# A change to a kernel

A Trainium2 kernel in raw Bass. Each change is traced through the code before it is run; then its result is given, and at the end why.

## The inputs

From the reference program:

~~~python
D_MODEL = 1024
BATCH = 1
SEQ = 512
DEPTH = 1
NORM_EPS = 1e-6
N_MOD = 6
RW_HEADS = 8
RW_HEAD_DIM = 64
RW_WIDTH = RW_HEADS * RW_HEAD_DIM
RW_DECAY_LORA = 64
RW_AAA_LORA = 64
RW_GATE_LORA = 128
RW_GN_EPS = 64e-5
RW_COLS = 3 * RW_WIDTH + RW_DECAY_LORA + RW_AAA_LORA + RW_GATE_LORA
NSA_HEADS = 8
NSA_KV_GROUPS = 2
NSA_HPG = NSA_HEADS // NSA_KV_GROUPS
NSA_HEAD_DIM = 64
NSA_WIDTH = NSA_HEADS * NSA_HEAD_DIM
NSA_KV_WIDTH = NSA_KV_GROUPS * NSA_HEAD_DIM
NSA_N_BRANCH = 3
NSA_COLS = NSA_WIDTH + 6 * NSA_KV_WIDTH + NSA_N_BRANCH * NSA_HEADS
CMP_LEN = 32
CMP_STRIDE = 16
CMP_RATIO = CMP_LEN // CMP_STRIDE
CMP_HIDDEN = 256
SEL_BLK = 64
SEL_RATIO = SEL_BLK // CMP_STRIDE
SEL_TOPN = 16
WINDOW = 512
Q_BLK = 128
ROPE_THETA = 10000.0
MASK_NEG = -1e30
SEL_FORCE = 1e9
N_BRANCHES = 2
MERGE_COLS = N_BRANCHES * D_MODEL
IN_COLS = RW_COLS + NSA_COLS + MERGE_COLS
N_EXPERT_GROUPS = 4
EXPERTS_PER_GROUP = 8
N_EXPERTS = N_EXPERT_GROUPS * EXPERTS_PER_GROUP
~~~

The reference program's inputs, by name, type and shape:

~~~text
x: float32 [1, 512, 1024]
c: float32 [1, 1024]
w_ada: float32 [1, 1024, 6144]
b_ada: float32 [1, 6144]
norm_mix_g: float32 [1, 1024]
w_in: float32 [1, 1024, 5144]
rwkv_mu: float32 [1, 1792]
rwkv_w0: float32 [1, 512]
rwkv_w2: float32 [1, 64, 512]
rwkv_a0: float32 [1, 512]
rwkv_a2: float32 [1, 64, 512]
rwkv_g2: float32 [1, 128, 512]
rwkv_kk: float32 [1, 512]
rwkv_ka: float32 [1, 512]
rwkv_rk: float32 [1, 8, 64]
rwkv_ln_w: float32 [1, 512]
rwkv_ln_b: float32 [1, 512]
cmp_pe_k: float32 [1, 32, 64]
cmp_w1_k: float32 [1, 2048, 256]
cmp_w2_k: float32 [1, 256, 64]
cmp_pe_v: float32 [1, 32, 64]
cmp_w1_v: float32 [1, 2048, 256]
cmp_w2_v: float32 [1, 256, 64]
p_rwkv: float32 [1, 512, 1024]
p_nsa: float32 [1, 512, 1024]
w_out: float32 [1, 1024, 1024]
norm_ffn_g: float32 [1, 1024]
w_router_grp: float32 [1, 1024, 4]
b_router_grp: float32 [1, 4]
w_router_exp: float32 [1, 1024, 32]
b_router_exp: float32 [1, 32]
moe_w_gate: float32 [1, 32, 1024, 512]
moe_w_up: float32 [1, 32, 1024, 512]
moe_w_down: float32 [1, 32, 512, 1024]
norm_final_g: float32 [1024]
~~~

## The kernel

This version passes the check below. Parts that the changes do not touch are left out, as marked.

~~~python
from contextlib import ExitStack
import numpy as np
import concourse.bass as bass
from concourse import mybir
P = 128
D = 1024
T = 512
NT = T // P
KD = D // P
RW = 512
HEADS = 8
HD = 64
# ... lines 13 to 19 left out
E = 32
# ... lines 21 to 24 left out
NPAIR = E // 2
# ... lines 26 to 41 left out
def constants():
# ... lines 43 to 79 left out
    at, cols, n, common = {}, [], 0, 0
# ... lines 81 to 127 left out
def build(nc, A, out):
# ... lines 129 to 141 left out
    with ExitStack() as top:
        stage_sems = []
        def sem(name):
            stage_sems.append(nc.alloc_semaphore(name))
            return stage_sems[-1]
# ... lines 147 to 161 left out
        ps = top.enter_context(nc.psum_tensor("ps", [P, 8, 512], F32))
# ... lines 163 to 173 left out
        s_const, s_const2 = sem("s_const"), sem("s_const2")
        s_part = [[sem(f"s_part{n}_{m}") for m in range(len(units[n][1]))] for n in range(FRONT)]
# ... lines 176 to 182 left out
        def give_back(eng, name):
            eng.sem_inc(unit_free[where[index[name]]], 1)
# ... lines 185 to 198 left out
        class Chain:
            def __init__(self, eng, s):
                self.eng, self.s, self.n = eng, s, 0
            def __call__(self, ins):
                self.n += 1
                ins.then_inc(self.s, 1)
                self.eng.wait_ge(self.s, self.n)
# ... lines 206 to 272 left out
        s_c, s_h, s_small = sem("s_c"), sem("s_h"), sem("s_small")
        s_csig, s_dve, s_bf, s_par, s_parT = sem("s_csig"), sem("s_dve"), sem("s_bf"), sem("s_par"), sem("s_parT")
        s_acc, s_modp, s_mod, s_zp, s_ze, s_zbz, s_shift = (sem(f"s_{x}") for x in
            "acc modp mod zp ze zbz shift".split())
        c_ld, c_pe, c_kc, c_blk, c_g1, c_th, c_h, c_kT, c_dve, c_v0 = (
            sem(f"c_{n}") for n in "ld pe kc blk g1 th h kT dve v0".split())
        c_fill = sem("c_fill")
        s_gd = [sem(f"s_gd{n}") for n in range(2)]
        (w_ld, w_th, w_kk, w_sq, w_ss, w_lp, w_e, w_rk, w_use, w_b, w_A, w_rn, w_pool, w_job,
         w_jobA, w_jobD) = (
            sem(f"w_{n}") for n in "ld th kk sq ss lp e rk use b A rn pool job jobA jobD".split())
        junk1 = ps[:, 6:8, :].rearrange("p b n -> p (b n)")
        s_bz, s_bias = sem("s_bz"), sem("s_bias")
        s_gst, s_gld, s_x0, s_x, s_xst = (sem(f"s_{n}") for n in "gst gld x0 x xst".split())
        s_ak, s_pk, s_csil = sem("s_ak"), sem("s_pk"), sem("s_csil")
# ... lines 288 to 291 left out
        s_u3, s_wa, s_wz, s_rb = (sem(f"s_{n}") for n in "u3 wa wz rb".split())
        x_sq, x_ms, x_rt, x_rs, x_sc, x_T, x_ev, s_u1 = (sem(f"x_{n}") for n in "sq ms rt rs sc T ev u1".split())
# ... lines 294 to 327 left out
        with nc.Block() as block:
            @block.sync
            def _(sp):
# ... lines 331 to 345 left out
                for m, rows in enumerate((inv, invT)):
                    for k in range(P // SUB):
                        r = slice(SUB * k, SUB * k + SUB)
                        sp.dma_start(inv_dram[m, r, :].rearrange("t (h c) -> h t c", c=SUB), rows[r, :, :]).then_inc(s_xst, 16)
# ... lines 350 to 352 left out
            def _(pool):
# ... lines 354 to 422 left out
                for n in range(2):
# ... lines 424 to 431 left out
                    pool.sem_inc(c_blk, 1)
                pool.wait_ge(c_ld, 96)
            @block.scalar
            def _(act):
# ... lines 436 to 451 left out
                for n in range(2 * NT):
                    i, b = n // 2, n % 2
                    act.wait_ge(x_T, n + 1)
                    act.activation(uT[:, 4 * b:4 * b + 4, P * i:P * i + P],
                                   ps[:, n % 4, :].rearrange("p (k t) -> p k t", k=4), ACT.Copy).then_inc(x_ev, 1)
                act.wait_ge(s_parT, 1)
                act.activation(par[:, :], ps[:, 6, 0:34], ACT.Copy).then_inc(s_mod, 1)
                nshift = 0
                for n, (kind, _, i, _) in enumerate(ztiles):
# ... lines 461 to 487 left out
                    else:
                        act.activation(dst, src, ACT.Sigmoid if kind in ("zg", "gs") else ACT.Copy).then_inc(s_ze, 1)
# ... lines 490 to 506 left out
                    for k, kind, c in jobs_after(n, "HVWAKG"):
# ... lines 508 to 510 left out
                        elif kind == "V":
                            act.activation(vt[:, :, P * c:P * c + P], side(k).rearrange("p (i d) -> p i d", i=NT),
                                           ACT.Copy).then_inc(w_jobA, 1)
# ... lines 514 to 518 left out
                        elif kind == "G":
                            if c == 0:
                                act.wait_ge(s_shift, ZT_TILES)
                            for b in range(P // SUB):
                                r = slice(SUB * b, SUB * b + SUB)
                                ins = act.activation(gram[r, :, c % 2, c // 2, :],
                                                     side(k)[r, :].rearrange("p (c t) -> p c t", c=NT)[:, :, r], ACT.Copy)
                            ins.then_inc(w_jobA, 1)
                        elif kind == "K":
                            act.activation(hp[:, c, :], side(k)[:, 0:256], ACT.Copy).then_inc(w_jobA, 1)
# ... lines 529 to 535 left out
                    if n == 34:
                        act.wait_ge(s_gst, 16)
                        act.wait_ge(c_kc, 64)
                        for b in range(P // SUB):
                            r = slice(SUB * b, SUB * b + SUB)
                            act.dma_start(low[r, :, :], gram_dram[r, :].rearrange("s (h t) -> h s t", t=SUB)).then_inc(s_gld, 16)
                    for _, _, c in jobs_after(n, "X"):
                        act.wait_ge(c_g1, c + 1)
                        act.activation(h2, h1, ACT.Tanh, scale=float(np.sqrt(2 / np.pi))).then_inc(c_th, 1)
                    if n in exp_at:
# ... lines 546 to 551 left out
                        act.activation(ee[:, :], logp[:, :], ACT.Exp, scale=DK).then_inc(w_e, 1)
                        lp = chunks(logp[:, :])
                        act.activation(chunks(ei[:, :]), lp[:, :, 1:], ACT.Exp, scale=-DK).then_inc(w_e, 1)
                        act.activation(e0s[:, c % 2, :], lp[:, :, 0], ACT.Exp, scale=-DK).then_inc(w_e, 1)
                    for u in ada_later[n]:
                        act.wait_ge(s_modp, u + 1)
                        act.activation(mod[:, u // 2, 512 * (u % 2):512 * (u % 2) + 512], ps[:, 4 + u % 2, :],
                                       ACT.Copy).then_inc(s_mod, 1)
            @block.vector
            def _(dve):
                link = Chain(dve, s_dve)
                dve.wait_ge(s_csig, 1)
                link(dve.tensor_tensor(csil[:, :], crow[:, :], csig[:, :], ALU.mult))
                dve.sem_inc(s_csil, 1)
                def ada(u):
# ... lines 567 to 578 left out
                    dve.sem_inc(s_acc, 1)
# ... lines 580 to 582 left out
                def x_root(i):
# ... lines 584 to 586 left out
                    dve.reciprocal(xrs[:, i:i + 1], xrt[:, i:i + 1]).then_inc(x_rs, 1)
# ... lines 588 to 614 left out
                dve.sem_inc(s_mod, 4)
# ... lines 616 to 626 left out
                dve.sem_inc(s_acc, 4)
# ... lines 628 to 635 left out
                dve.sem_inc(s_wa, 1)
# ... lines 637 to 646 left out
                def scan_and_key(c):
# ... lines 648 to 657 left out
                    dve.sem_inc(w_lp, 1)
# ... lines 659 to 677 left out
                def compressed_hidden(k, c):
# ... lines 679 to 685 left out
                    dve.sem_inc(w_jobD, 1)
# ... lines 687 to 707 left out
                def inverse_rows(first, last):
                    for s_ in range(first, last):
                        t = slice(s_ + 1, SUB)
# ... lines 711 to 716 left out
                for n in range(len(ztiles) + 1):
# ... lines 718 to 729 left out
                    if n == 10:
                        dve.wait_ge(w_jobA, by_act[job_at["H", 0]])
                        link(dve.tensor_scalar(norms[:, :], norms[:, :], 1e-12, None, ALU.max))
                        dve.reciprocal(norms[:, :], norms[:, :]).then_inc(w_rn, 1)
                    for k, what, c in jobs_after(n - 1, "SBPXC"):
                        dve.wait_ge(w_job, k + 1)
                        if what == "P":
# ... lines 737 to 739 left out
                            dve.sem_inc(c_pe, 1)
# ... lines 741 to 753 left out
                    if n == 39:
                        inverse_rows(20, SUB - 1)
                        dve.sem_inc(s_x, 1)
# ... lines 757 to 777 left out
            def _(pe):
# ... lines 779 to 822 left out
                def side_job(k, kind, c):
# ... lines 824 to 835 left out
                    elif kind in "WA":
                        pe.wait_ge(w_th, 1)
                        r = slice(0, HD) if kind == "W" else slice(HD, P)
                        ins = pe.matmul(side(k), lora[r, P * c:P * c + P], zrT[r, 12, :], start=True, stop=True)
                    elif kind == "G":
                        ct, r = c // 2, slice(HD * (c % 2), HD * (c % 2) + HD)
# ... lines 842 to 850 left out
                    elif kind == "K":
# ... lines 852 to 854 left out
                        for l in range(16):
                            r = slice(HD * (l % 2), HD * (l % 2) + HD)
# ... lines 857 to 899 left out
                for n, (kind, name, i, c0) in enumerate(ztiles):
# ... lines 901 to 944 left out
                    if 6 <= n < 6 + CT:
# ... lines 946 to 952 left out
                        if c == CT - 1:
                            pe.wait_ge(w_ss, CT)
                            pe.sem_inc(w_job, 1)
# ... lines 956 to 965 left out
        probT = [alloc(stage2, f"probT{n}", [P, 2, T]) for n in range(2)]
# ... lines 967 to 975 left out
        (a_bf, a_qT, a_q, a_kT, a_k, a_sc, a_dve, a_cad, a_csub, a_cex, a_cp, a_cT, a_cTe, a_S, a_mx, a_ex, a_rc, a_scl, a_TR,
         a_evD, a_evA, a_PV, a_o, a_oe) = (
            sem(f"a_{n}") for n in ("bf qT q kT k sc dve cad csub cex cp cT cTe S mx ex rc scl TR "
                                    "evD evA PV o oe").split())
        a_col = sem("a_col")
        items = [(j, i, b) for j in range(CT) for i in (3, 0, 2, 1) for b in range(2)]
        NI = len(items)
        GI = NI // CT
        LAG = 3
        def rows_of(t):
            return P * (items[t][1] + 1)
        with nc.Block() as block:
# ... lines 988 to 996 left out
            def _(pool):
                for t in range(NI):
# ... lines 999 to 1001 left out
                    for g in range(2):
                        h3 = 3 * (4 * g + j) + 1 + items[t][2]
                        p_ = prob[t % 4][:, g, 0:rows_of(t)]
# ... lines 1005 to 1007 left out
            def _(dve):
                link = Chain(dve, a_dve)
# ... lines 1010 to 1019 left out
                def rows(g):
                    return pcs[:, g, :].rearrange("p (m n) -> p m n", n=32)
                def compressed(step):
                    for g in range(2):
                        if step == 0:
# ... lines 1025 to 1028 left out
                            dve.sem_inc(a_cad, 1)
                        elif step == 1:
                            link(dve.tensor_reduce(cmx[:, g, :], rows(g), AX, ALU.max))
                        elif step == 2:
                            dve.tensor_tensor(rows(g), rows(g), cmx[:, g, :].unsqueeze(2).to_broadcast([P, NT * CT, 32]),
                                              ALU.subtract).then_inc(a_csub, 1)
                        elif step == 3:
                            dve.wait_ge(a_cex, g + 1)
                            link(dve.tensor_reduce(csum[:, g, :], rows(g), AX, ALU.add))
                            link(dve.reciprocal(csum[:, g, :], csum[:, g, :]))
                            link(dve.tensor_tensor(csum[:, g, :], csum[:, g, :],
                                                   gseen[:, g, :, :].rearrange("p i j -> p (i j)"), ALU.mult))
                        elif step == 4:
                            dve.tensor_tensor(rows(g), rows(g), csum[:, g, :].unsqueeze(2).to_broadcast([P, NT * CT, 32]),
                                              ALU.mult).then_inc(a_cp, 1)
                for t in range(NI + LAG):
                    if t < NI:
# ... lines 1046 to 1048 left out
                        dve.tensor_reduce(mx[:, t % 4, :], ps[:, 2 * (t % 2):2 * (t % 2) + 2, 0:rows_of(t)], AX, ALU.max,
                                          negate=True).then_inc(a_mx, 1)
                    if 1 <= t <= NI:
                        dve.wait_ge(a_ex, t)
                        dve.reciprocal(rsum[:, (t - 1) % 4, :], rsum[:, (t - 1) % 4, :]).then_inc(a_rc, 1)
                    if t < 5:
                        compressed(t)
                    e = t - LAG
                    if e >= 0 and e % 2 == 0:
                        dve.wait_ge(a_TR, e + 1)
                        if e >= 2:
                            dve.wait_ge(a_PV, e - 1)
                        dve.tensor_copy(probT[e % 2][:, :, 0:rows_of(e)], ps[:, 4:6, 0:rows_of(e)]).then_inc(a_evD, 1)
            @block.scalar
            def _(act):
                for i in range(NT):
                    act.wait_ge(a_qT, i + 1)
# ... lines 1066 to 1071 stand in the diff
                            act.wait_ge(a_TR, t - 3)
                        n = rows_of(t)
                        for g in range(2):
                            ins = act.activation(prob[t % 4][:, g, 0:n], ps[:, 2 * (t % 2) + g, 0:n], ACT.Exp,
                                                 bias=mx[:, t % 4, g:g + 1], accum_out=rsum[:, t % 4, g:g + 1])
                        ins.then_inc(a_ex, 1)
                    if t == 2:
# ... lines 1079 to 1090 stand in the diff
                    o = (t - LAG - 1) // GI - 1
                    if o >= 0 and (t - LAG - 1) % GI == 0:
                        act.wait_ge(a_o, o + 1)
                        act.activation(ynT[:, o, :], ps[:, 6 + o % 2, :], ACT.Copy).then_inc(a_oe, 1)
            @block.tensor
            def _(pe):
# ... lines 1097 to 1105 left out
                for i in range(NT):
                    pe.wait_ge(a_q, i + 1)
                    for j in range(CT):
                        for g in range(2):
                            r = slice(HD * g, HD * g + HD)
# ... lines 1111 to 1116 left out
                def scores(t):
# ... lines 1118 to 1120 left out
                    for g in range(2):
                        r = slice(HD * g, HD * g + HD)
                        pe.matmul(ps[:, 2 * (t % 2) + g, 0:rows_of(t)], qT[r, j, P * i:P * i + P], kT[r, b, 0:rows_of(t)],
# ... lines 1124 to 1128 left out
                def evicted(t):
                    pe.wait_ge((a_evD, a_evA)[t % 2], t // 2 + 1)
                def turned(t):
# ... lines 1132 to 1137 left out
                    ins.then_inc(a_TR, 1)
                def weighted(t):
# ... lines 1140 to 1146 left out
                    for k in range(i + 1):
                        for g in range(2):
                            ins = pe.matmul(ps[HD * g:HD * g + HD, 6 + j % 2, P * i:P * i + P],
                                            kv[:, k, 256 * b + P + HD * g:256 * b + P + HD * g + HD],
                                            probT[t % 2][:, g, P * k:P * k + P], start=(first and k == 0), stop=False)
                    ins.then_inc(a_PV, 1)
                    if last:
                        pe.wait_ge(a_cTe, 1)
                        for g in range(2):
                            r = slice(32 * j, 32 * j + 32)
# ... lines 1157 to 1159 left out
                for t in range(NI + LAG + 1):
                    if t < NI:
                        scores(t)
                    if t == 7:
                        pe.wait_ge(a_cp, 2)
                        evicted(t - LAG - 1)
# ... lines 1166 to 1170 left out
                    if 0 <= t - LAG < NI:
                        turned(t - LAG)
                    if 0 <= t - LAG - 1:
                        weighted(t - LAG - 1)
# ... lines 1175 to 1187 left out
        q_ld, q_yc, q_sq, q_v, q_s, q_yb, q_done = (sem(f"q_{n}") for n in "ld yc sq v s yb done".split())
# ... lines 1189 to 1194 left out
        def norm_step(dve, link, i, step):
# ... lines 1196 to 1208 left out
            elif step == 2:
                dve.wait_ge(q_s, i + 1)
                link(dve.reciprocal(hs_[:, i, :], hs_[:, i, :]))
# ... lines 1212 to 1242 left out
        g_gr, g_ge, g_xd, g_x0, g_diag, g_t1, g_t1D, g_t1A, g_x1, g_x1D, g_x1A = (
            sem(f"g_{n}") for n in "gr ge xd x0 diag t1 t1D t1A x1 x1D x1A".split())
        g_ng, g_ne = sem("g_ng"), sem("g_ne")
        g_t2, g_t2e, g_x2, g_x2e = (sem(f"g_{n}") for n in "t2 t2e x2 x2e".split())
        g_kb, g_kbe, g_w, g_we, g_u, g_ue, g_y, g_ye, g_s, g_se, g_dve, g_pool = (
            sem(f"g_{n}") for n in "kb kbe w we u ue y ye s se dve pool".split())
        halves = (slice(0, HD), slice(HD, P))
        def sub(n):
            return slice(SUB * n, SUB * n + SUB)
# ... lines 1252 to 1271 left out
        with nc.Block() as block:
            @block.sync
            def _(sp):
                for m, d_ in enumerate((xd, xdT)):
# ... lines 1276 to 1282 left out
            def _(pool):
                link = Chain(pool, g_pool)
# ... lines 1285 to 1306 left out
            def _(dve):
                link = Chain(dve, g_dve)
# ... lines 1309 to 1327 left out
                def normed(i, step):
                    if step == 0:
                        dve.wait_ge(g_ye, 2 * (i + 1))
                    norm_step(dve, link, i, step)
                def w_out(c):
# ... lines 1333 to 1336 left out
                    dve.sem_inc(g_we, 1)
                def state_out(c):
# ... lines 1339 to 1348 left out
                    dve.sem_inc(g_se, 1)
# ... lines 1350 to 1352 left out
                for k in range(2):
                    for q_ in range(2):
                        low_rows(k, q_)
                    if k:
                        normed(0, 0)
# ... lines 1358 to 1360 left out
                    if k:
                        normed(0, 1)
# ... lines 1363 to 1367 left out
                    if k:
                        normed(0, 2)
# ... lines 1370 to 1372 left out
                    if k:
                        normed(0, 3)
                        normed(0, 4)
                        normed(1, 0)
                    state_out(2 * k)
                    if k:
                        normed(1, 1)
                    w_out(2 * k + 1)
                    if k:
                        normed(1, 2)
                        normed(1, 3)
                        normed(1, 4)
# ... lines 1385 to 1392 left out
                for step in range(5):
                    normed(2, step)
            @block.scalar
            def _(act):
                for k in range(2):
                    for q_ in range(2):
                        n = 2 * k + q_
                        act.wait_ge(g_ng, n + 1)
                        act.activation(nsa_kept(n + 2), ps[:, (0, 1, 6, 0)[n], :], ACT.Copy).then_inc(g_ne, 1)
                        act.wait_ge(g_t1, n + 1)
                        act.activation(t1[q_][sub(3), :, :, 0:SUB], wide8(2 + q_, SUB)[sub(3), :, :, :], ACT.Copy)\
                            .then_inc(g_t1A, 1)
                    act.wait_ge(g_x0, 4)
                    for q_ in range(2):
                        act.wait_ge(g_x1, 2 * k + q_ + 1)
                        for n in (2, 0):
                            act.activation(xf[q_][sub(n), :, :, sub(n + 1)], wide8(4 + q_, SUB)[sub(n), :, :, :], ACT.Copy)\
# ... lines 1410 to 1413 left out
                    for q_ in range(2):
                        act.wait_ge(g_x2, 2 * k + q_ + 1)
                        act.activation(xf[q_][halves[0], :, :, HD:P], wide8(4 + q_)[halves[0], :, :, :], ACT.Copy)\
                            .then_inc(g_x2e, 1)
                    for c in (2 * k, 2 * k + 1):
                        for m in range(2):
                            act.wait_ge(g_kb, 2 * c + m + 1)
                            act.activation(kb[:, m, :], ps[:, 6 + m, :], ACT.Copy).then_inc(g_kbe, 1)
                        act.wait_ge(g_u, c + 1)
                        act.activation(usb, ps[:, 2, :].rearrange("p (h d) -> p h d", h=HEADS), ACT.Copy).then_inc(g_ue, 1)
# ... lines 1424 to 1426 left out
                        for p_ in range(2):
                            act.activation(y[:, c, :, HD * p_:HD * p_ + HD],
                                           ps[:, 4 + p_, 0:256].rearrange("p (j d) -> p j d", j=4), ACT.Copy)\
# ... lines 1430 to 1435 left out
            def _(pe):
# ... lines 1437 to 1521 left out
                def by_state(c, rows, banks, first, last):
                    for h_ in range(HEADS):
                        ct, p_ = h_ // 2, h_ % 2
                        r = halves[p_]
                        ins = pe.matmul(ps[:, banks[p_], HD * ct:HD * ct + HD], zrT[r, rows + ct, P * c:P * c + P],
                                        state[r, ct, :], start=(first and ct == 0), stop=(last and ct == CT - 1))
                    return ins
                def by_gram(g_, a_, rhs, banks, first, last):
                    for h_ in range(HEADS):
                        ct, p_ = h_ // 2, h_ % 2
                        for n, r in enumerate(halves):
# ... lines 1533 to 1536 left out
                def recur(c):
# ... lines 1538 to 1552 left out
                    for h_ in range(HEADS):
                        for n, r in enumerate(halves):
# ... lines 1555 to 1567 left out
                    if c < NT - 1:
                        for n, right in enumerate((value, lambda h_: usb[:, h_, :])):
# ... lines 1570 to 1595 left out
        q_g, q_fin, q_dve, q_pool = (sem(f"q_{n}") for n in "g fin dve pool".split())
        with nc.Block() as block:
            @block.gpsimd
            def _(pool):
                norm_bonus(pool, Chain(pool, q_pool), NT - 1)
# ... lines 1601 to 1605 left out
            def _(dve):
                link = Chain(dve, q_dve)
# ... lines 1608 to 1630 left out
        wts = alloc(top, "wts", [P, 2, NT])
# ... lines 1632 to 1638 left out
        gf = mod[:, 0, :]
        eps = alloc(top, "eps", [P, 1])
        fss, frt = (alloc(top, f"f{n}", [P, NT]) for n in ("ss", "rt"))
        uT = alloc(top, "uT2", [P, KD, T])
        more.append(alloc(top, "ring2", [P, R2 - RP, SLOT]))
# ... lines 1644 to 1656 left out
        (m_yT, m_yTe, m_p, m_mg, m_mT, m_mTe, m_o, m_h, m_dve, m_h0, m_g, m_wr, m_lg, m_bias, m_wg) = (
            sem(f"m_{n}") for n in "yT yTe p mg mT mTe o h dve h0 g wr lg bias wg".split())
        m_gt = [sem(f"m_gt{n}") for n in range(2)]
        n2s = alloc(top, "n2s", [P, 4, NT])
        xss2, xms2, xrt2, xrs2 = (n2s[:, n, :] for n in range(4))
        n2_sq, n2_ms, n2_rt, n2_rs, n2_u, n2_row, n2_T, n2_ev = (sem(f"n2_{n}") for n in "sq ms rt rs u row T ev".split())
# ... lines 1663 to 1684 left out
        rx, ex, sx, kx, mx_, bx, px, ox, qx = (rb(n, [P, 2, NT]) for n in "r e s k m b p o q".split())
# ... lines 1686 to 1699 left out
        r_a, r_b, r_e, r_oh, r_rk, r_dve, r_at, r_tab, r_sl, r_ov, r_row = (
            sem(f"r_{n}") for n in "a b e oh rk dve at tab sl ov row".split())
        xg = zrT[:, 0:4, :].rearrange("p (b a) n -> p b (a n)", b=2)
        xgT = zrT[:, 4:8, :].rearrange("p (b a) (k t) -> p b (a k) t", b=2, t=P)
        yo = zrT[:, 8:12, :].rearrange("p (b a) n -> p b (a n)", b=2)
        act_g, hd = zrT[:, 12, :], zrT[:, 13, :]
        hdT = hdT_[:, :].rearrange("p (j t) -> p j t", t=P)
        x_in = [sem(f"x_in{q_}") for q_ in range(2)]
        y_st = [sem(f"y_st{q_}") for q_ in range(2)]
        e_xT, e_xe, e_g, e_sl, e_u, e_hd, e_hT, e_he, e_d, e_y = (
            sem(f"e_{n}") for n in "xT xe g sl u hd hT he d y".split())
        v_ld, v_idx, v_x, v_xT, v_xe, v_g, v_sl, v_hd, v_hT, v_he, v_d, v_y, v_seen = (
            sem(f"v_{n}") for n in "ld idx x xT xe g sl hd hT he d y seen".split())
# ... lines 1713 to 1715 left out
        x_clear, r_ya, r_ent, r_wp, r_wt = (sem(n) for n in ("x_clear", "r_ya", "r_ent", "r_wp", "r_wt"))
        e_mat, e_diag, e_wat, e_dve, f_c = (sem(n) for n in ("e_mat", "e_diag", "e_wat", "e_dve", "f_c"))
        late_units = (("d", NPAIR - 2), ("u", NPAIR - 1), ("d", NPAIR - 1))
        rest = {(kind, b): [sem(f"rest_{kind}{b}_{n}") for n in range(2)] for kind, b in late_units}
        v_tok, v_wt, v_m1, v_m2, v_m, v_cm, v_c = (sem(f"v_{n}") for n in "tok wt m1 m2 m cm c".split())
        y_rows = y_dram.rearrange("(j i p) d -> i j p d", j=2, p=P)
        def place_of(kind, b, half):
            if b == 0 and kind != "d":
                pos = 2 * "gu".index(kind)
            elif kind == "d":
                pos = 4 + 6 * b + (2 if b < NPAIR - 1 else 0)
# ... lines 1727 to 1751 left out
        def need_expert(eng, kind, b):
            out = []
            for half in range(2):
                s_, turns = place_of(kind, b, half)
                eng.wait_ge(unit_in[s_], 16 * turns + (total[s_] + 16))
                out.append(expert_slot(s_, 4 if kind == "d" else KD))
            return out
        def expert_done(eng, kind, b):
            for half in range(2):
                eng.sem_inc(unit_free[place_of(kind, b, half)[0]], 1)
        def wait(eng, s_, v):
            if v > 0:
                eng.wait_ge(s_, v)
        def matrix(b):
            return zrT[:, 2 + b % 2, :].rearrange("p (i t) -> p i t", i=NT)
# ... lines 1767 to 1773 stand in the diff
            eng.wait_ge(r_ov, 1)
            n_over = eng.value_load(over[0:1, OVER:16], min_val=0, max_val=OVER)
            with eng.If(n_over > 0):
                first()
                with eng.Fori(0, OVER) as v:
                    body(v)
                if last is not None:
                    last()
# ... lines 1782 to 1787 stand in the diff
            def _(sp):
                def gate(i):
                    sp.dma_start(gates[:, i % 2, :, :], gates_dram[:, P * i:P * i + P, :].rearrange("b p n -> p b n"))\
# ... lines 1791 to 1805 left out
                sp.dma_start(gf, A["norm_final_g"].partition_broadcast(P)).then_inc(f_ld, 16)
                for kind, b in (("g", 0), ("u", 0), ("g", 1), ("d", 0), ("u", 1)):
                    load_expert(sp, kind, b)
                for b in range(2, NPAIR - 1):
                    for kind in "gdu":
                        load_expert(sp, kind, b - (kind == "d"))
                load_expert(sp, "g", NPAIR - 1)
# ... lines 1813 to 1823 left out
                            else:
                                sp.dma_start(expert_slot(s_, KD)[:, 4 * c:4 * c + 4, :], gu[1][e_][:, 4 * c:4 * c + 4, :])\
                                    .then_inc((unit_in[s_], rest[kind, b][half])[c], 16)
                for q_ in range(2):
# ... lines 1828 to 1834 stand in the diff
                    sp.wait_ge(e_d, 2 * NPAIR)
                def body(v):
                    e_ = sp.value_load(over[0:1, bass.ds(v, 1)], min_val=0, max_val=E - 1)
                    for m in range(2):
                        sp.dma_start(expert_slot(m, KD), gu[m][e_]).then_inc(v_ld, 16)
                    sp.dma_start(expert_slot(2, 4), dn[e_]).then_inc(v_ld, 16)
                    sp.wait_ge(v_d, v + 1)
                    sp.sem_inc(v_seen, 1)
                further(sp, first, body)
                sp.wait_ge(m_wr, 80)
# ... lines 1845 to 1851 stand in the diff
            def _(pool):
                pool.memset(eps[:, :], 1e-6).then_inc(f_eps, 1)
                pool.wait_ge(m_yTe, NT)
                pool.dma_start(grow2, A["norm_ffn_g"][0].partition_broadcast(P)).then_inc(m_g, 16)
# ... lines 1856 to 1869 left out
                def store(b):
                    pool.wait_ge(e_y, 2 * b + 2)
                    pool.indirect_dma_start(y_dram, bass.IndirectOffsetOnAxis(ap=y_at[:, b:b + 1], axis=0), yo[:, b % 2, :],
# ... lines 1873 to 1879 left out
                for b in range(NPAIR):
                    if b + 2 < NPAIR:
                        gather(b + 2)
                    if b < NPAIR - 1:
                        store(b)
                for q_ in range(2):
                    pool.wait_ge(y_st[q_], 16 * (NPAIR // 2 - q_))
                def first():
                    pool.wait_ge(e_xT, NPAIR)
                    pool.wait_ge(e_wat, 1)
                def body(v):
                    pool.tensor_copy(idx[:, 0:1], slots[:, bass.ds(v + NPAIR, 1)]).then_inc(v_idx, 1)
                    pool.tensor_copy(ovw[:, 0:1], tok_at[:, bass.ds(v + NPAIR, 1)]).then_inc(v_tok, 1)
                    pool.tensor_copy(ovw[:, 1:2], w_at[:, bass.ds(v + NPAIR, 1)]).then_inc(v_wt, 1)
                    pool.wait_ge(v_idx, v + 1)
                    pool.sem_inc(v_seen, 1)
                    pool.indirect_dma_start(xg[:, 0, :], None, u2_dram,
                                            bass.IndirectOffsetOnAxis(ap=idx[:, 0:1], axis=0),
                                            bounds_check=T - 1, oob_is_err=False).then_inc(v_x, 16)
# ... lines 1899 to 1904 stand in the diff
                    act.wait_ge(m_yT, n + 1)
                    act.activation(yrT[:, :, P * n:P * n + P], ps[:, n, :].rearrange("p (j t) -> p j t", j=4), ACT.Copy)\
                        .then_inc(m_yTe, 1)
                for n in range(8):
                    act.wait_ge(m_mT, n + 1)
                    act.activation(mgT[:, 4 * (n % 2):4 * (n % 2) + 4, P * (n // 2):P * (n // 2) + P],
                                   ps[:, (4 if n < 6 else 2) + n % 2, :].rearrange("p (k t) -> p k t", k=4), ACT.Copy)\
                        .then_inc(m_mTe, 1)
                def h_out(i):
                    for n in (2 * i, 2 * i + 1):
                        act.wait_ge(n2_T, n + 1)
                        act.activation(uT[:, 4 * (n % 2):4 * (n % 2) + 4, P * i:P * i + P],
                                       ps[:, n % 4, :].rearrange("p (k t) -> p k t", k=4), ACT.Copy).then_inc(n2_ev, 1)
# ... lines 1918 to 1936 left out
                def finish(b):
                    act.wait_ge(e_hT, b + 1)
                    wait(act, e_d, 2 * b)
                    act.activation(hdT, ps[:, 6, :].rearrange("p (j t) -> p j t", j=4), ACT.Copy).then_inc(e_he, 1)
                silu(0)
                for b in range(1, NPAIR):
                    silu(b)
                    finish(b - 1)
                finish(NPAIR - 1)
                act.wait_ge(f_eps, 1)
                act.activation(frt[:, 0:1], eps[:, :], ACT.Sqrt).then_inc(f_warm, 1)
                def first():
                    act.wait_ge(e_hd, NPAIR)
                def body(v):
# ... lines 1951 to 1957 stand in the diff
                    if i:
                        act.wait_ge(f_sq, i)
                    act.activation(junk, h[:, i, :], ACT.Square, accum_out=fss[:, i:i + 1]).then_inc(f_sq, 1)
                    act.wait_ge(f_sq, i + 1)
                    act.activation(frt[:, i:i + 1], fss[:, i:i + 1], ACT.Sqrt, bias=eps[:, :], scale=1.0 / D)\
                        .then_inc(f_rt, 1)
            @block.vector
            def _(dve):
                link = Chain(dve, m_dve)
                for n in range(8):
                    i, j = n // 2, n % 2
                    cols = slice(512 * j, 512 * j + 512)
# ... lines 1970 to 1973 left out
                    for b in range(2):
                        link(dve.tensor_tensor(tmps[:, b, :], gates[:, i % 2, b, cols], branch(n, b), ALU.mult))
                    dve.tensor_tensor(mg[:, i, cols], tmps[:, 0, :], tmps[:, 1, :], ALU.add).then_inc(m_mg, 1)
                dve.wait_ge(m_mg, 8)
                dve.sem_inc(unit_free[R2 - 1], 1)
# ... lines 1979 to 1982 left out
                for i in range(NT):
                    for j in range(2):
                        cols = slice(512 * j, 512 * j + 512)
                        dve.wait_ge(m_o, n + 1)
                        link(dve.tensor_tensor(tmps[:, 0, :], ps[:, 4 + n % 3, :], mod[:, 2, cols], ALU.mult))
                        dve.tensor_tensor(h[:, i, cols], h[:, i, cols], tmps[:, 0, :], ALU.add).then_inc(m_h, 1)
# ... lines 1989 to 1993 left out
                    dve.reciprocal(xrs2[:, i:i + 1], xrt2[:, i:i + 1]).then_inc(n2_rs, 1)
# ... lines 1995 to 2008 left out
                link = Chain(dve, r_dve)
# ... lines 2010 to 2064 left out
                link(dve.scalar_tensor_tensor(B_, B_, NPAIR - 1.0, O_, ALU.add, ALU.subtract))
# ... lines 2066 to 2090 left out
                link(dve.reciprocal(wts[:, 0, :], den[:, :]))
                link(TT(wts[:, 1, :], wts[:, 0, :], e2[:, :], ALU.mult))
# ... lines 2093 to 2098 left out
                link(TT(w_blk[:, :, :], oh_blk[:, :, :], wts[:, :, :].rearrange("p j i -> p (j i)").unsqueeze(2)
# ... lines 2100 to 2114 left out
                def finish(b, *one):
                    for c in one or range(2):
# ... lines 2117 to 2121 left out
                        dve.tensor_tensor(yo[:, b % 2, 512 * c:512 * c + 512], ps[:, 2 + c, :],
                                          mod[:, 5, 512 * c:512 * c + 512], ALU.mult).then_inc(e_y, 1)
                e_link = Chain(dve, e_dve)
                def places(b):
                    e_link(dve.scalar_tensor_tensor(toks[:, :], C("tile_down")[:, 0:NT], float(P),
                                                    tok_at[:, b:b + 1].to_broadcast([P, NT]), ALU.mult, ALU.add))
                    e_link(TT(matrix(b), C("iota").unsqueeze(1).to_broadcast([P, NT, P]),
                              toks[:, :].unsqueeze(2).to_broadcast([P, NT, P]), ALU.is_equal))
                    e_link(TS(matrix(b), matrix(b), w_at[:, b:b + 1], None, ALU.mult))
                    dve.sem_inc(e_mat, 1)
# ... lines 2132 to 2136 left out
                for b in range(1, NPAIR):
                    finish(b - 1)
                    gated(b)
                    if b + 1 < NPAIR:
                        tokens(b + 1)
                    if b == NPAIR - 2:
                        dve.wait_ge(e_wat, 1)
                        places(NPAIR - 1)
                        for j in range(2):
                            dve.tensor_scalar(diag[:, j, :], C("ident"), wts[:, j, NT - 1:NT], None, ALU.mult)\
                                .then_inc(e_diag, 1)
                f_link = Chain(dve, f_dve)
                def summed(i):
                    for j in range(2):
                        dve.wait_ge(f_in[2 * i + j], 16)
                        f_link(dve.scalar_tensor_tensor(h[:, i, :], ya[2 * i + j], wts[:, j, i:i + 1], h[:, i, :], ALU.mult,
                                                        ALU.add))
                finish(NPAIR - 1, 0)
                summed(0)
                finish(NPAIR - 1, 1)
                def first():
                    pass
                def body(v):
# ... lines 2160 to 2172 left out
                    dve.sem_inc(v_seen, 1)
# ... lines 2174 to 2182 left out
                def last():
                    dve.wait_ge(v_c, NT * OVER)
                further(dve, first, body, last)
                dve.wait_ge(f_ld, 16)
# ... lines 2187 to 2206 stand in the diff
                for n in range(NT):
                    src = yr(n)
                    for j in range(4):
                        ins = pe.transpose(ps[:, n, P * j:P * j + P], src[:, j, :], ident)
# ... lines 2211 to 2239 left out
                pe.sem_inc(unit_free[0], 1)
# ... lines 2241 to 2362 left out
                for b in range(1, NPAIR):
# ... lines 2364 to 2367 left out
                    if b + 1 < NPAIR:
                        tokens(b + 1)
                hidden(NPAIR - 1)
                down(NPAIR - 1)
                def first():
                    pe.wait_ge(e_y, 2 * NPAIR)
                    pe.wait_ge(e_xe, NPAIR)
                def body(v):
# ... lines 2376 to 2400 left out
                    for i in range(NT):
                        for c in range(2):
                            ins = pe.matmul(ps[:, bank_of[i] + c, :], mat_over[:, i, :], yo_over[:, 512 * c:512 * c + 512],
                                            start=True, stop=True)
                        ins.then_inc(v_cm, 1)
# ... lines 2406 to 2424 stand in the diff
        'cmp_pe_v', 'cmp_w1_v', 'cmp_w2_v', 'p_rwkv', 'p_nsa', 'w_out', 'norm_ffn_g', 'w_router_grp',
        'b_router_grp', 'w_router_exp', 'b_router_exp', 'moe_w_gate', 'moe_w_up', 'moe_w_down', 'norm_final_g']
def kernel(**inputs):
    import numpy as _np
# ... lines 2429 to 2444 left out
~~~

## The check

Each version is built for the chip and then run in the instruction-level simulator with its race detector on. The run must end, and the outputs must be finite and agree with the reference within bounds. A version can fail by a data race, a semaphore race, a deadlock, NaN or inf, wrong values, a read of memory that it has not written, or a refusal by the build. The simulator fills memory that was never written with NaN and refuses most reads of bytes that still belong to an earlier tile.

## Change 1, to the kernel above

~~~diff
--- before.py
+++ after.py
@@ -1066,6 +1066,12 @@
                     act.activation(qT[:, :, P * i:P * i + P], ps[:, i, :].rearrange("p (j t) -> p j t", j=CT),
                                    ACT.Copy, scale=HD ** -0.5).then_inc(a_q, 1)
                 for t in range(NI + LAG + 2):
+                    e = t - LAG
+                    if 0 <= e < NI and e % 2 == 1:
+                        act.wait_ge(a_TR, e + 1)
+                        if e >= 2:
+                            act.wait_ge(a_PV, e - 1)
+                        act.activation(probT[e % 2][:, :, 0:rows_of(e)], ps[:, 4:6, 0:rows_of(e)], ACT.Copy).then_inc(a_evA, 1)
                     if t < NI:
                         act.wait_ge(a_mx, t + 1)
                         if t >= 4:
@@ -1079,12 +1085,6 @@
                         for g in range(2):
                             act.wait_ge(a_csub, g + 1)
                             act.activation(pcs[:, g, :], pcs[:, g, :], ACT.Exp).then_inc(a_cex, 1)
-                    e = t - LAG
-                    if 0 <= e < NI and e % 2 == 1:
-                        act.wait_ge(a_TR, e + 1)
-                        if e >= 2:
-                            act.wait_ge(a_PV, e - 1)
-                        act.activation(probT[e % 2][:, :, 0:rows_of(e)], ps[:, 4:6, 0:rows_of(e)], ACT.Copy).then_inc(a_evA, 1)
                     if t == 7:
                         act.wait_ge(a_cT, 1)
                         act.activation(pcT[:, :, :], ps[:, 4:6, :], ACT.Copy).then_inc(a_cTe, 1)
@@ -1767,7 +1767,7 @@
         diag = wr[:, :, :].rearrange("p k n -> p (k n)")[:, 0:2 * P].rearrange("p (j t) -> p j t", j=2)
         yo_over = zrT[:, 6:8, :].rearrange("p a n -> p (a n)")
         mat_over = zrT[:, 0, :].rearrange("p (i t) -> p i t", i=NT)
-        bank_of = (0, 4, 6, 2)
+        bank_of = (4, 6, 2, 0)
         def two_banks(i):
             return ps[:, bank_of[i]:bank_of[i] + 2, :].rearrange("p b n -> p (b n)")
         def further(eng, first, body, last=None):
@@ -1782,6 +1782,7 @@
         ya = [(uT, mg)[j][:, :, :].rearrange("p a b -> p (a b)")[:, D * i:D * i + D] for i in range(NT) for j in range(2)]
         f_in = [sem(f"f_in{n}") for n in range(2 * NT)]
         f_ld, f_warm, f_eps, f_h, f_sq, f_rt, f_o, f_out, f_dve = (sem(f"f_{n}") for n in "ld warm eps h sq rt o out dve".split())
+        f_p, f_pool, f_rs, f_op, f_w = (sem(f"f_{n}") for n in "p pool rs op w".split())
         out_t = out[0].rearrange("(i p) d -> i p d", p=P)
         with nc.Block() as block:
             @block.sync
@@ -1828,7 +1829,7 @@
                     sp.wait_ge(y_st[q_], 16 * (NPAIR // 2 - q_))
                     s_, turns = place_of("g", NPAIR - 1, q_)
                     sp.wait_ge(unit_free[s_], turns + 1 + fills[s_])
-                for i in range(NT):
+                for i in (3, 0, 2, 1):
                     for j in range(2):
                         sp.dma_start(ya[2 * i + j], y_rows[i, j]).then_inc(f_in[2 * i + j], 16)
                 def first():
@@ -1845,7 +1846,10 @@
                 sp.wait_ge(m_h0, 16)
                 sp.wait_ge(f_ld, 16)
                 for i in range(NT):
-                    sp.wait_ge(f_o, i + 1)
+                    if i == 0:
+                        sp.wait_ge(f_op, 1)
+                    else:
+                        sp.wait_ge(f_o, i)
                     sp.dma_start(out_t[i], ya[2 * i]).then_inc(f_out, 16)
                 sp.wait_ge(f_out, 16 * NT)
             @block.gpsimd
@@ -1899,6 +1903,15 @@
                     pool.wait_ge(v_c, NT * v + NT)
                     pool.sem_inc(v_seen, 1)
                 further(pool, first, body)
+                link = Chain(pool, f_pool)
+                for j in range(2):
+                    pool.wait_ge(f_w, j + 1)
+                    link(pool.tensor_tensor(h[:, 2, :], h[:, 2, :], ya[4 + j], ALU.add))
+                pool.sem_inc(f_p, 1)
+                pool.wait_ge(f_ld, 16)
+                pool.wait_ge(f_rs, 1)
+                link(pool.tensor_scalar(ya[0], h[:, 0, :], frt[:, 0:1], None, ALU.mult))
+                pool.tensor_tensor(ya[0], ya[0], gf, ALU.mult).then_inc(f_op, 1)
             @block.scalar
             def _(act):
                 for n in range(NT):
@@ -1951,7 +1964,10 @@
                     act.wait_ge(v_g, v + 1)
                     act.activation(act_g, ps[:, 0, :], ACT.Silu).then_inc(v_sl, 1)
                 further(act, first, body)
-                junk = ps[:, 0:2, :].rearrange("p b n -> p (b n)")
+                junk = ps[:, 4:6, :].rearrange("p b n -> p (b n)")
+                for j in range(2):
+                    act.wait_ge(f_in[4 + j], 16)
+                    act.activation(ya[4 + j], ya[4 + j], ACT.Copy, scale=wts[:, j, 2:3]).then_inc(f_w, 1)
                 act.wait_ge(f_warm, 1)
                 for i in range(NT):
                     act.wait_ge(f_h, i + 1)
@@ -2187,20 +2203,25 @@
                 def whole(i):
                     dve.wait_ge(f_c, i + 1)
                     dve.tensor_tensor(h[:, i, :], h[:, i, :], two_banks(i), ALU.add).then_inc(f_h, 1)
+                def root_turned(i):
+                    dve.wait_ge(f_rt, i + 1)
+                    dve.reciprocal(frt[:, i:i + 1], frt[:, i:i + 1]).then_inc(f_rs, 1)
                 def normed(i):
-                    dve.wait_ge(f_rt, i + 1)
-                    f_link(dve.reciprocal(frt[:, i:i + 1], frt[:, i:i + 1]))
+                    dve.wait_ge(f_rs, i + 1)
                     dve.scalar_tensor_tensor(ya[2 * i], h[:, i, :], frt[:, i:i + 1], gf, ALU.mult, ALU.mult)\
                         .then_inc(f_o, 1)
                 summed(1)
                 whole(0)
-                summed(2)
                 whole(1)
-                for i in range(2, NT):
-                    normed(i - 2)
-                    whole(i)
-                normed(NT - 2)
-                normed(NT - 1)
+                root_turned(0)
+                dve.wait_ge(f_p, 1)
+                whole(2)
+                root_turned(1)
+                normed(1)
+                whole(3)
+                for i in (2, 3):
+                    root_turned(i)
+                    normed(i)
             @block.tensor
             def _(pe):
                 ident = C("ident")
@@ -2406,19 +2427,19 @@
                 def last():
                     pe.wait_ge(v_c, NT * OVER)
                 further(pe, first, body, last)
+                last_tile = NT - 1
+                pe.wait_ge(e_diag, 2)
+                for j in range(2):
+                    pe.wait_ge(f_in[2 * last_tile + j], 16)
+                    for c in range(2):
+                        pe.matmul(ps[:, bank_of[last_tile] + c, :], diag[:, j, :], ya[2 * last_tile + j][:, 512 * c:512 * c + 512],
+                                  start=(j == 0), stop=False)
                 pe.wait_ge(e_y, 2 * NPAIR)
                 pe.wait_ge(e_mat, 1)
                 for i in range(NT):
-                    if i == NT - 1:
-                        pe.wait_ge(e_diag, 2)
-                        for j in range(2):
-                            pe.wait_ge(f_in[2 * i + j], 16)
                     for c in range(2):
-                        cols = slice(512 * c, 512 * c + 512)
-                        terms = [(diag[:, j, :], ya[2 * i + j][:, cols]) for j in range(2)] if i == NT - 1 else []
-                        terms.append((matrix(NPAIR - 1)[:, i, :], yo[:, (NPAIR - 1) % 2, cols]))
-                        for m, (one, rows) in enumerate(terms):
-                            ins = pe.matmul(ps[:, bank_of[i] + c, :], one, rows, start=(m == 0), stop=(m == len(terms) - 1))
+                        ins = pe.matmul(ps[:, bank_of[i] + c, :], matrix(NPAIR - 1)[:, i, :],
+                                        yo[:, (NPAIR - 1) % 2, 512 * c:512 * c + 512], start=(i < last_tile), stop=True)
                     ins.then_inc(f_c, 1)
 _INS = ['x', 'c', 'w_ada', 'b_ada', 'norm_mix_g', 'w_in', 'rwkv_mu', 'rwkv_w0', 'rwkv_w2', 'rwkv_a0', 'rwkv_a2',
         'rwkv_g2', 'rwkv_kk', 'rwkv_ka', 'rwkv_rk', 'rwkv_ln_w', 'rwkv_ln_b', 'cmp_pe_k', 'cmp_w1_k', 'cmp_w2_k',
~~~

### Trace

1. Hunks in the diff's order.
   - Attention, ScalarE: the odd-`e` copy of `ps[:, 4:6]` into `probT[1]` moves from after the Exp of trip `t` to before it. Semaphores a_TR, a_PV, a_evA.
   - `bank_of` becomes (4, 6, 2, 0).
   - Five new semaphores: f_p, f_pool, f_rs, f_op, f_w.
   - SP loads `ya` in tile order 3, 0, 2, 1. The store of tile 0 waits f_op, and tile i waits f_o ≥ i.
   - Pool tail: two adds into `h[:, 2, :]`, then the normalisation of tile 0 into `ya[0]`.
   - ScalarE: `junk` moves to banks 4-5, and two scaled in-place copies of `ya[4]`, `ya[5]` are added.
   - DVE: `summed(2)` goes, and `normed` is split into `root_turned` and `normed`.
   - PE: the diag matmuls of tile 3 run before the e_y wait.

2. Attention: can ScalarE now wait for something its own later Exp must supply? At t=4, e=1, it waits `a_TR` 2, which is `turned(1)` in PE trip 4.
   - PE reaches that after `scores(4)`, whose score bank was last read by Exp 2 (ScalarE trip 2).
   - `turned(1)` needs the normalised prob of item 1. That comes from DVE's reciprocal in trip 2 (`dve.wait_ge(a_ex, t)`, value 2) and from Pool.
   - It also needs banks 4-5 free of item 0. DVE copies them in trip 3, whose waits reach a_ex 3 (Exp 2) and a_cex 2 (ScalarE trip 2). No ingredient needs Exp 4.

3. Middle trip t=8, e=5: a_TR 6 and a_PV 4.
   - PE trip 8 needs the eviction of item 4, in DVE trip 7, and that needs at most a_ex 7.
   - `turned(4)` shares banks 4-5 with the `pcT` transposes of PE trip 7. Their copy, `a_cTe`, is in ScalarE trip 7 behind Exp 7, all before trip 8.
   - a_PV 4 is `weighted(3)`, PE trip 7, fed by the odd copy of ScalarE trip 6.
   - In PE trip 7, `evicted(3)` asks a_evA 2, given in ScalarE trip 6.

   Last odd copy: NI=32, e=31, t=34. There is no Exp left, since t ≥ NI, so the move changes nothing. The data waits moved with the copy, so its read of `ps` and write of `probT[1]` keep their ordering.

4. `bank_of` in the overflow path: `ps[:, bank_of[i] + c, :]` now writes 4-5, 6-7, 2-3, 0-1. Could a bank still be in use? Every cm matmul reads `yo_over`, the end of the expert chain (gate, hidden, transpose, down), so earlier banks of the body have been consumed by then. PE's waits at lines 2376-2400 are left out. The next body's input gather is issued by Pool only after `pool.wait_ge(v_c, NT * v + NT)`, so all four bank pairs are read out before it. `two_banks` uses the same tuple.

5. Early diag matmuls: banks 0-1 are written before `pe.wait_ge(e_y, 2 * NPAIR)`. Is anyone still reading those banks? The body shows the gate in bank 0 (`ps[:, 0, :]`), and `finish` on DVE reads `ps[:, 2 + c, :]`, so the yet unfinished down outputs are in banks 2-3. The lines of `hidden` are left out. Gate and up results are consumed to form hd, and PE's transposes of hd and `down(NPAIR - 1)` come before the new matmuls, so those reads are behind a wait that PE has passed. When overflow runs, `pe.wait_ge(v_c, NT * OVER)` in `last` covers it.

6. Operands of the diag matmuls: e_diag 2 comes from DVE at b = NPAIR-2, and f_in[6], f_in[7] from SP. Does SP wait on something after these matmuls? Its printed waits are y_st, which counts stores of b < NPAIR-1, and the release of the last gate unit. Both precede. There is no cycle.

7. Flags: j=0 has `start=True` in banks 0 and 1, j=1 adds. Tiles 0-2 then start groups in banks 4-7 and 2-3. Tile 3 has `start=(i < last_tile)` = False and adds. The Trainium skill's PSUM page says that `first_mm` clears bits over the whole bank that it writes and no other. No matmul starts a group in bank 0 or 1 between, so the partial sum survives. Tiles 0-2 still stand behind the e_y and e_mat waits.

8. `junk = ps[:, 4:6, :]`: the Square of tile 0 writes banks 4-5, the new pair of tile 0. ScalarE waits `f_h` ≥ 1, incremented by `whole(0)` on completing its read of those banks. That add waited f_c 1, the last PE matmul there. Later tiles use 6-7, 2-3, 0-1, so no collision arises.

9. ScalarE copies: `ya[4 + j]` after `f_in[4 + j]` ≥ 16, scale `wts[:, j, 2:3]`.
   - Is a pointer scale allowed? The ScalarE page gives scale as an immediate or a per-partition pointer operand, and Copy is in every table set, so the Sqrt warm-up is not at odds with it.
   - `wts` was written by DVE in the router, long before the expert work that ScalarE has waited for.
   - DVE no longer reads `ya[4]`, `ya[5]`, because `summed(2)` is gone.
   - If these are narrow floats, one extra rounding of a contribution follows, which is small.

10. Pool adds: f_w 1 then 2, each followed by the chain's wait, then `f_p` 1. Do they race with `h[:, 2, :]`? DVE's overflow additions end at v_c, awaited by Pool in its body. Earlier writes precede the experts. DVE's next access is `whole(2)`, behind `dve.wait_ge(f_p, 1)`. All operands are `h` and `ya` in SBUF, so Pool's lack of PSUM access is not touched.

11. Pool normalisation: it reads `h[:, 0, :]`, `frt[:, 0:1]`, `gf`.
    - `whole(0)` leads to f_h 1, then f_rt 1, then the reciprocal, then `f_rs` 1, so both inputs are complete.
    - `ya[0]` was last read by `summed(0)`, chained earlier on DVE.
    - `f_ld` 16 covers gf. The two ops are separated by `link`, and f_op sits on the second.

12. DVE tail: whole 0, 1; root 0 (f_rt 1); f_p; whole 2; root 1; normed 1; whole 3; roots and norms 2, 3. Could f_p wait for f_rs? Pool gives f_p before it waits `f_rs`, and f_w precedes ScalarE's first f_h wait, so no loop forms. `normed(i)` waits f_rs i+1, produced in order 1, 2, 3, 4.
    - f_o becomes 1, 2, 3 for tiles 1, 2, 3, matching SP's `f_o` ≥ i. Tile 0 uses f_op.
    - `normed(2)` overwrites `ya[4]` after f_p; `normed(3)` overwrites `ya[6]` after f_c 4. Matmuls complete in program order, so the early diag reads are over.
    - `f_link` is now used only in `summed`, and its count is kept by the object.

13. The f_in semaphores are one per load, so SP's new order changes no threshold. Five more semaphores come against the 256 on the core, of which some are reserved; the total cannot be formed from the printed lines.

14. Forecast: no fault was found on the printed lines. The riskiest access is the early accumulation into banks 0-1. It closes on the order of hd transposes and `down(NPAIR - 1)` before it, and on `start=(i < last_tile)` after it. Residual doubt lies in the left-out lines of `hidden` and in the builder's treatment of a pointer scale with Copy.

Verdict before the run: it passes the check (chance of passing: 87 in 100).

### Result

The version passed the check. It also gave the right result on a Trainium2 chip.

## Why change 1 passed

A near version was refused by the build:

~~~text
ValueError: I-5183: Engine Pool is invalid for TensorScalarPtr instruction. Must be DVE. A scalar_tensor_tensor runs only on the Vector engine (DVE), and the compiler refuses the program. Use nc.vector.scalar_tensor_tensor
  line 2459, in kernel: build(nc, aps, out)
  line 1855, in build: @block.gpsimd
  line 1909, in _: link(pool.scalar_tensor_tensor(h[:, 2, :], ya[4 + j], wts[:, j, 2:3], h[:, 2, :], ALU.mult, ALU.add))
~~~

From that version to this one:

~~~diff
--- before.py
+++ after.py
@@ -1783,5 +1783,5 @@
         f_in = [sem(f"f_in{n}") for n in range(2 * NT)]
         f_ld, f_warm, f_eps, f_h, f_sq, f_rt, f_o, f_out, f_dve = (sem(f"f_{n}") for n in "ld warm eps h sq rt o out dve".split())
-        f_p, f_pool, f_rs, f_op = (sem(f"f_{n}") for n in "p pool rs op".split())
+        f_p, f_pool, f_rs, f_op, f_w = (sem(f"f_{n}") for n in "p pool rs op w".split())
         out_t = out[0].rearrange("(i p) d -> i p d", p=P)
         with nc.Block() as block:
@@ -1847,8 +1847,8 @@
                 sp.wait_ge(f_ld, 16)
                 for i in range(NT):
-                    if i < 2:
-                        sp.wait_ge(f_op, i + 1)
+                    if i == 0:
+                        sp.wait_ge(f_op, 1)
                     else:
-                        sp.wait_ge(f_o, i - 1)
+                        sp.wait_ge(f_o, i)
                     sp.dma_start(out_t[i], ya[2 * i]).then_inc(f_out, 16)
                 sp.wait_ge(f_out, 16 * NT)
@@ -1906,11 +1906,11 @@
                 link = Chain(pool, f_pool)
                 for j in range(2):
-                    pool.wait_ge(f_in[4 + j], 16)
-                    link(pool.scalar_tensor_tensor(h[:, 2, :], ya[4 + j], wts[:, j, 2:3], h[:, 2, :], ALU.mult, ALU.add))
+                    pool.wait_ge(f_w, j + 1)
+                    link(pool.tensor_tensor(h[:, 2, :], h[:, 2, :], ya[4 + j], ALU.add))
                 pool.sem_inc(f_p, 1)
                 pool.wait_ge(f_ld, 16)
-                for i in range(2):
-                    pool.wait_ge(f_rs, i + 1)
-                    pool.scalar_tensor_tensor(ya[2 * i], h[:, i, :], frt[:, i:i + 1], gf, ALU.mult, ALU.mult).then_inc(f_op, 1)
+                pool.wait_ge(f_rs, 1)
+                link(pool.tensor_scalar(ya[0], h[:, 0, :], frt[:, 0:1], None, ALU.mult))
+                pool.tensor_tensor(ya[0], ya[0], gf, ALU.mult).then_inc(f_op, 1)
             @block.scalar
             def _(act):
@@ -1966,4 +1966,7 @@
                 further(act, first, body)
                 junk = ps[:, 4:6, :].rearrange("p b n -> p (b n)")
+                for j in range(2):
+                    act.wait_ge(f_in[4 + j], 16)
+                    act.activation(ya[4 + j], ya[4 + j], ACT.Copy, scale=wts[:, j, 2:3]).then_inc(f_w, 1)
                 act.wait_ge(f_warm, 1)
                 for i in range(NT):
@@ -2215,4 +2218,5 @@
                 whole(2)
                 root_turned(1)
+                normed(1)
                 whole(3)
                 for i in (2, 3):
~~~

The place most easily broken is the work handed to Pool for tile 2. The near version did the weighted add there in one instruction, `link(pool.scalar_tensor_tensor(h[:, 2, :], ya[4 + j], wts[:, j, 2:3], h[:, 2, :], ALU.mult, ALU.add))`, and the build refused it: the message says that a scalar_tensor_tensor runs only on DVE. That rule comes from the message.

This version splits the work. ScalarE scales in place with `scale=wts[:, j, 2:3]` and increments `f_w`; Pool waits `f_w` and does only `pool.tensor_tensor(h[:, 2, :], h[:, 2, :], ya[4 + j], ALU.add)`. The normalisation of tile 0 likewise becomes a `pool.tensor_scalar` and a `pool.tensor_tensor`, with `link` between them. Tile 1 returns to DVE as `normed(1)`, so SP waits `f_op` 1 for tile 0 and `f_o` ≥ i for the rest.

Order holds too: `dve.wait_ge(f_p, 1)` stands before `whole(2)`, and `f_rs` 1 before Pool reads `frt[:, 0:1]`. In PSUM, the early partial sum of tile 3 sits alone in banks 0-1, and its last matmul has `start=(i < last_tile)`, False there, so it adds. `junk` lies in banks 4-5, which `whole(0)` has read before `f_h` reaches 1.

The trace in hindsight. The forecast was right. Steps 7 to 12 decided it: the flags in banks 0-1, `junk` after f_h 1, and the counts of f_w, f_p, f_rs, f_op and f_o all recount as stated.

Step 10 tested Pool's operands only by memory ("all operands are `h` and `ya` in SBUF") and never asked whether the opcode is legal on Pool, which is what the near version failed on; its words are true.

Steps 4 and 5 rested partly on the left-out PE body and `hidden`; step 3 on the left-out lines around `turned`. The result settles the doubts of step 14 for this version: the pointer scale with Copy builds, and the early matmuls in banks 0-1 gave right values in the simulator and on a chip.

To carry over. When work moves from VectorE to Pool, check that each instruction form is accepted on Pool, not only that its operands are in SBUF; a scalar_tensor_tensor is refused there. Then recount every semaphore whose increments are now divided between engines.
